# Self-attention reworked to score heads in pairs: query hi/lo layout, row-split score matmuls, and the order of softmax, transposes and weighing

A Trainium2 kernel in Tile, reviewed for correctness before it was run.

## The reference

~~~python
import jax
import jax.numpy as jnp
from jax import lax
import numpy as np
D_MODEL = 1024
BATCH = 1
SEQ = 512
DEPTH = 1
N_MEM = 256
GRID_W = 64
EPS = 1e-6
ATT_HEADS = 8
ATT_KV_HEADS = 2
ATT_HEAD_DIM = 64
ATT_Q_DIM = ATT_HEADS * ATT_HEAD_DIM
ATT_KV_DIM = ATT_KV_HEADS * ATT_HEAD_DIM
ATT_BLOCK = 128
ROPE_THETA = 10000.0
ROPE_PAIRS_PER_AXIS = ATT_HEAD_DIM // 4
HG_HEADS = 4
HG_HEAD_K = 128
HG_HEAD_V = 128
HG_KEY_DIM = HG_HEADS * HG_HEAD_K
HG_VAL_DIM = HG_HEADS * HG_HEAD_V
HG_CHUNK = 32
MIX_WIDTH = ATT_Q_DIM + HG_VAL_DIM
IN_SPLITS = (ATT_Q_DIM, ATT_KV_DIM, ATT_KV_DIM, HG_KEY_DIM, HG_KEY_DIM, HG_KEY_DIM, HG_VAL_DIM, HG_VAL_DIM)
N_IN = ATT_Q_DIM + 2 * ATT_KV_DIM + 3 * HG_KEY_DIM + 2 * HG_VAL_DIM
X_HEADS = 4
X_HEAD_DIM = D_MODEL // X_HEADS
D_FF = 2816
CONV_W = 3
kernel_name = "hymba_axial_gqa_hgrn2_sandwich_convffn"
def rmsnorm(x, g):
    xf = x.astype(jnp.float32)
    y = xf * lax.rsqrt(jnp.mean(xf * xf, axis=-1, keepdims=True) + EPS)
    return (y * g.astype(jnp.float32)).astype(x.dtype)
def split_columns(p, sizes):
    idx = np.cumsum(np.array(sizes))[:-1].tolist()
    return jnp.split(p, idx, axis=-1)
def axial_rope_tables(n):
    rows = n // GRID_W
    r, c = jnp.meshgrid(jnp.arange(rows), jnp.arange(GRID_W), indexing="ij")
    inv = jnp.power(ROPE_THETA, -jnp.arange(ROPE_PAIRS_PER_AXIS, dtype=jnp.float32) / ROPE_PAIRS_PER_AXIS)
    ang = jnp.concatenate([r.reshape(-1, 1).astype(jnp.float32) * inv,
                           c.reshape(-1, 1).astype(jnp.float32) * inv], axis=-1)
    return jnp.cos(ang), jnp.sin(ang)
def apply_rope(x, cos, sin):
    b, n, h, d = x.shape
    xp = x.reshape(b, n, h, d // 2, 2)
    x0, x1 = xp[..., 0], xp[..., 1]
    c = cos[None, :, None, :].astype(x.dtype)
    s = sin[None, :, None, :].astype(x.dtype)
    return jnp.stack([x0 * c - x1 * s, x0 * s + x1 * c], axis=-1).reshape(b, n, h, d)
def axial_gqa_attention(q, k, v):
    b, n = q.shape[0], q.shape[1]
    grp = ATT_HEADS // ATT_KV_HEADS
    nb = n // ATT_BLOCK
    qb = jnp.moveaxis(q.reshape(b, nb, ATT_BLOCK, ATT_KV_HEADS, grp, ATT_HEAD_DIM), 1, 0)
    scale = ATT_HEAD_DIM ** -0.5
    def one_block(qblk):
        s = jnp.einsum("bqhgd,bkhd->bhgqk", qblk, k).astype(jnp.float32) * scale
        p = jax.nn.softmax(s, axis=-1).astype(v.dtype)
        return jnp.einsum("bhgqk,bkhd->bqhgd", p, v)
    o = lax.map(one_block, qb)
    return jnp.moveaxis(o, 0, 1).reshape(b, n, ATT_Q_DIM)
def bidirectional_gated_scan(q, logf_fwd, logf_bwd, v):
    b, n, h, kd = q.shape
    vd = v.shape[-1]
    nc = n // HG_CHUNK
    def flip(a):
        return a[:, ::-1]
    qs = jnp.stack([q, flip(q)])
    lf = jnp.stack([logf_fwd, flip(logf_bwd)])
    vs = jnp.stack([v, flip(v)])
    ks = -jnp.expm1(lf)
    def to_chunks(a):
        a = a.reshape(2, b, nc, HG_CHUNK, h, a.shape[-1])
        return jnp.transpose(a, (2, 0, 1, 4, 3, 5))
    tri = jnp.tril(jnp.ones((HG_CHUNK, HG_CHUNK), dtype=bool))[:, :, None]
    def step(S, xs):
        qx, kx, vx, lx = xs
        bcum = jnp.cumsum(lx, axis=-2)
        diff = bcum[..., :, None, :] - bcum[..., None, :, :]
        dec = jnp.exp(jnp.where(tri, diff, -jnp.inf))
        a = jnp.einsum("...tk,...sk,...tsk->...ts", qx, kx, dec)
        o_intra = jnp.einsum("...ts,...sv->...tv", a, vx)
        o_inter = jnp.einsum("...tk,...kv->...tv", qx * jnp.exp(bcum), S)
        b_last = bcum[..., -1:, :]
        k_dec = kx * jnp.exp(b_last - bcum)
        S_new = jnp.exp(b_last[..., 0, :])[..., :, None] * S + jnp.einsum("...sk,...sv->...kv", k_dec, vx)
        return S_new, o_intra + o_inter
    S0 = jnp.zeros((2, b, h, kd, vd), jnp.float32)
    _, out = lax.scan(step, S0, (to_chunks(qs), to_chunks(ks), to_chunks(vs), to_chunks(lf)))
    out = jnp.transpose(out, (1, 2, 0, 4, 3, 5)).reshape(2, b, n, h, vd)
    return out[0] + flip(out[1])
def hgrn2_group(q, zf_fwd, zf_bwd, i_in, g, lb, out_g):
    b, n = q.shape[0], q.shape[1]
    def heads(a, d):
        return a.reshape(b, n, HG_HEADS, d)
    def log_forget(z, lb_dir):
        f = lb_dir + (1.0 - lb_dir) * jax.nn.sigmoid(z.astype(jnp.float32))
        return heads(jnp.log(f), HG_HEAD_K)
    qf = heads(jax.nn.silu(q.astype(jnp.float32)), HG_HEAD_K)
    o = bidirectional_gated_scan(qf, log_forget(zf_fwd, lb[0]), log_forget(zf_bwd, lb[1]),
                                 heads(i_in.astype(jnp.float32), HG_HEAD_V))
    o = rmsnorm(o, out_g).reshape(b, n, HG_VAL_DIM)
    return (o * jax.nn.silu(g.astype(jnp.float32))).astype(g.dtype)
def memory_cross_attention(h, m, wq, wkv, wo):
    b, n = h.shape[0], h.shape[1]
    nm = m.shape[1]
    q = (h @ wq).reshape(b, n, X_HEADS, X_HEAD_DIM)
    kv = (m @ wkv).reshape(b, nm, 2, X_HEADS, X_HEAD_DIM)
    k, v = kv[:, :, 0], kv[:, :, 1]
    s = jnp.einsum("bqhd,bkhd->bhqk", q, k).astype(jnp.float32) * (X_HEAD_DIM ** -0.5)
    p = jax.nn.softmax(s, axis=-1).astype(v.dtype)
    o = jnp.einsum("bhqk,bkhd->bqhd", p, v).reshape(b, n, X_HEADS * X_HEAD_DIM)
    return o @ wo
def conv_ffn(h, w_up, conv_w, conv_b, w_down):
    n = h.shape[1]
    u = h @ w_up
    half = CONV_W // 2
    up = jnp.pad(u, ((0, 0), (half, half), (0, 0)))
    acc = conv_b
    for j in range(CONV_W):
        acc = acc + up[:, j:j + n] * conv_w[j]
    gate, val = jnp.split(acc, 2, axis=-1)
    return (jax.nn.silu(gate) * val) @ w_down
def setup_inputs(seed: int = 0) -> dict:
    key = jax.random.key(seed)
    ks = jax.random.split(key, 22)
    f32 = jnp.float32
    L = DEPTH
    def nrm(k, shape, scale):
        return jax.random.normal(k, shape, f32) * scale
    def gain(k, shape):
        return 1.0 + nrm(k, shape, 0.05)
    return {
        "x": nrm(ks[0], (BATCH, SEQ, D_MODEL), 1.0),
        "mem": nrm(ks[1], (BATCH, N_MEM, D_MODEL), 1.0),
        "pre_mix_g": gain(ks[2], (L, D_MODEL)),
        "w_in": nrm(ks[3], (L, D_MODEL, N_IN), D_MODEL ** -0.5),
        "q_norm_g": gain(ks[4], (L, ATT_HEAD_DIM)),
        "k_norm_g": gain(ks[5], (L, ATT_HEAD_DIM)),
        "hg_lb": nrm(ks[6], (2, L + 1, HG_KEY_DIM), 0.5),
        "hg_out_norm_g": gain(ks[7], (L, HG_HEAD_V)),
        "w_out": nrm(ks[8], (L, MIX_WIDTH, D_MODEL), MIX_WIDTH ** -0.5),
        "post_mix_g": gain(ks[9], (L, D_MODEL)),
        "pre_x_g": gain(ks[10], (L, D_MODEL)),
        "mem_norm_g": gain(ks[11], (L, D_MODEL)),
        "w_xq": nrm(ks[12], (L, D_MODEL, D_MODEL), D_MODEL ** -0.5),
        "w_xkv": nrm(ks[13], (L, D_MODEL, 2 * D_MODEL), D_MODEL ** -0.5),
        "w_xo": nrm(ks[14], (L, D_MODEL, D_MODEL), D_MODEL ** -0.5),
        "post_x_g": gain(ks[15], (L, D_MODEL)),
        "pre_ffn_g": gain(ks[16], (L, D_MODEL)),
        "w_up": nrm(ks[17], (L, D_MODEL, 2 * D_FF), D_MODEL ** -0.5),
        "conv_w": nrm(ks[18], (L, CONV_W, 2 * D_FF), CONV_W ** -0.5),
        "conv_b": nrm(ks[19], (L, 2 * D_FF), 0.02),
        "w_down": nrm(ks[20], (L, D_FF, D_MODEL), D_FF ** -0.5),
        "post_ffn_g": gain(ks[21], (L, D_MODEL)),
    }
def reference(x, mem, pre_mix_g, w_in, q_norm_g, k_norm_g, hg_lb, hg_out_norm_g, w_out, post_mix_g,
              pre_x_g, mem_norm_g, w_xq, w_xkv, w_xo, post_x_g, pre_ffn_g, w_up, conv_w, conv_b,
              w_down, post_ffn_g):
    b, n = x.shape[0], x.shape[1]
    cos, sin = axial_rope_tables(n)
    lb_all = jnp.cumsum(jax.nn.softmax(hg_lb.astype(jnp.float32), axis=1), axis=1)
    for l in range(DEPTH):
        h = rmsnorm(x, pre_mix_g[l])
        aq, ak, av, hq, hf_fwd, hf_bwd, hi, hg = split_columns(h @ w_in[l], IN_SPLITS)
        aq = rmsnorm(aq.reshape(b, n, ATT_HEADS, ATT_HEAD_DIM), q_norm_g[l])
        ak = rmsnorm(ak.reshape(b, n, ATT_KV_HEADS, ATT_HEAD_DIM), k_norm_g[l])
        av = av.reshape(b, n, ATT_KV_HEADS, ATT_HEAD_DIM)
        att = axial_gqa_attention(apply_rope(aq, cos, sin), apply_rope(ak, cos, sin), av)
        rec = hgrn2_group(hq, hf_fwd, hf_bwd, hi, hg, lb_all[:, l], hg_out_norm_g[l])
        mixed = jnp.concatenate([att, rec], axis=-1) @ w_out[l]
        x = x + rmsnorm(mixed, post_mix_g[l])
        h = rmsnorm(x, pre_x_g[l])
        m = rmsnorm(mem, mem_norm_g[l])
        x = x + rmsnorm(memory_cross_attention(h, m, w_xq[l], w_xkv[l], w_xo[l]), post_x_g[l])
        h = rmsnorm(x, pre_ffn_g[l])
        x = x + rmsnorm(conv_ffn(h, w_up[l], conv_w[l], conv_b[l], w_down[l]), post_ffn_g[l])
    return x
_drawn_inputs = setup_inputs
def setup_inputs(seed=0):
    import zlib
    import numpy as np
    out = dict(_drawn_inputs(seed))
    spreads = {}
    factors = {'q_norm_g': 8.0, 'k_norm_g': 8.0, 'conv_b': 4.099, 'hg_lb': 2.879}
    for name, (base, spread) in spreads.items():
        noise = np.random.default_rng([zlib.crc32(name.encode()), seed]).standard_normal(out[name].shape)
        drawn = base * np.exp(spread * noise) if base else spread * noise
        out[name] = jnp.asarray(drawn.astype(out[name].dtype))
    for name, factor in factors.items():
        out[name] = (out[name] * factor).astype(out[name].dtype)
    return out
~~~

## The kernel before

This version passed the check below.

Parts that the change does not touch are left out, as marked.

~~~python
from collections import deque
from contextlib import ExitStack
import numpy as np
import concourse.bass as bass
import concourse.tile as tile
from concourse import mybir
F32 = mybir.dt.float32
F32R = mybir.dt.float32r
BF16 = mybir.dt.bfloat16
U8 = mybir.dt.uint8
ACT = mybir.ActivationFunctionType
ALU = mybir.AluOpType
AX = mybir.AxisListType
PSUM = bass.MemoryType.PSUM
P = 128
D = 1024
T = 512
NB = T // P
KC = D // P
M = 256
MB = M // P
FF = 2816
NF = FF // P
EPS = 1e-6
UP_S = (6, 8, 10, 12, 14, 16, 18)
N_MIX, N_WHOLE = 66, 110 - 2 * len(UP_S)
N_DOWN = N_WHOLE + 4 * len(UP_S)
N_UNITS = N_DOWN + 42
NP = NF // 2
GROUPS = ((0, 4), (4, 8), (8, NP))
PRODUCTS = (("w11", "b"), ("t2", "s"), ("t1", "c"), ("w22", "o"), ("t3", "s"), ("t4", "c"), ("w21", "b"))
SUMS = (("t1", "w11", "w12"), ("t3", "w22", "w12"), ("t2", "w22", "t1"), ("t4", "w21", "t2"))
BLOCKS = ("w11", "w12", "w21", "w22")
UP_PRODUCTS = (("w11", 0), ("w22", 1), ("t2", 0), ("w21", 1), ("t3", 1), ("t1", 0), ("t4", 0))
LAY_AHEAD, LOAD_AHEAD = 3, (7, 5)
SIDES_AT = (19, 20)
LOW_FROM = {"diag": 0, "side": 512}
SEEDS_AT = frozenset(range(28, 46)) | frozenset(range(60, 66))
ADDS_AT = frozenset(range(56, 62))
NEG_GROUP = frozenset((p, 1) for p in (2, 5, 6))
AHEAD = 3
HOLD_BLOCK = 4
TURN_STEP, MEM_TURN, UP_TURN = 0, (0, 4), (0, 2)
NEG_SCALAR = frozenset(range(9, 33))
NEG_POOL = frozenset(range(33, 42))
CORE_SHARE, ATT_LEAD = 53.0, 4.0
KEY_TURNS = {1: (0, 1), 2: (2, 3)}
WARM, SPREAD_STEP = 4, 2
LEVELS = (1, 2, 4, 8, 16, 32, 64)
ASK = 3
MIX_ORDER = (0, 2, 3, 1)
TMP_BUFS = {'ta': 4, 'th': 4, 'tq': 3}
# ... lines 53 to 55 left out
class Act:
    def __init__(self, hi, lo):
        self.hi, self.lo = hi, lo
    def get(self, kc, sl):
# ... lines 60 to 76 left out
def layer(tc, io, out):
    nc = tc.nc
    ctx = ExitStack()
    pool = lambda name, **k: ctx.enter_context(tc.tile_pool(name=name, **k))
# ... lines 81 to 90 left out
    def small():
        return sm.tile([P, 16], F32, name="small", tag="small")
    def bank(tag):
        return ps.tile([P, 512], F32, name="ps_" + tag, tag=tag)
    def big(shape, dt=F32):
        return b8.tile(shape, dt, name="big", tag="big")
    def tmp2(shape=(P, 512), dt=F32, tag="ta"):
        return t2.tile(list(shape), dt, name="tmp2", tag=tag, bufs=TMP_BUFS[tag])
    def tmp4(shape, dt=F32):
        return t4.tile(shape, dt, name="tmp4", tag="tmp4")
    def split(hi, lo, src, eng=None):
        nc.scalar.copy(hi, src)
        (eng or nc.vector).tensor_sub(lo, src, hi.bitcast(F32))
    def split_scaled(hi, lo, src, factor):
        nc.scalar.mul(hi, src, factor)
        nc.vector.scalar_tensor_tensor(out=lo, in0=src, scalar=factor, in1=hi.bitcast(F32), op0=ALU.mult,
# ... lines 107 to 130 left out
    def raw_room(i):
        if i < N_DOWN:
# ... lines 133 to 135 left out
            return rawp.tile([P, 1024], F32, name="raw", tag="raw")
        k = (i - N_DOWN) % 4
        if k < 2:
            return rawp.tile([P, 1024], F32, name="raw", tag="raw")
# ... lines 140 to 160 left out
    def add_blocks(kind, raw, ahead):
        if kind == "diag":
            both = vp.tile([P, 1024], F32, name="both", tag="vv")
# ... lines 164 to 174 left out
    def issue():
# ... lines 176 to 183 left out
        wh = wp.tile([P, 1024], F32R, name="wh", tag="wh")
        wl = wp.tile([P, 1024], F32R, name="wl", tag="wl")
# ... lines 186 to 205 left out
    def plan_sums(out_name, first_name, second_name, u):
        n = width(u).stop - width(u).start
        def seed():
            t = dram.tile([P, n + 32], F32, name="sum_%s_%d" % (out_name, u), tag="sum_%s_%d" % (out_name, u))[:, :n]
# ... lines 210 to 251 left out
    R = 8
# ... lines 253 to 312 left out
    MM = 0.216
    def proj_fm(act, n, tag, use):
        o = bank(tag)
        w = unit(8)
        for kc in range(8):
            mm3(o[:, :n], (w[0][:, kc, :], w[1][:, kc, :]), act.get(kc, slice(0, n)), kc == 0, kc == 7)
            if kc % 2 and kc < 7:
                yield 6 * MM * n / 512
        use(o)
        yield 6 * MM * n / 512
    def proj_tm(act, tags, use, n=512):
        o = [bank(t) for t in tags]
        nk = 1024 // n
        for j in range(8 // nk):
# ... lines 327 to 335 left out
    def res_step(o, act, b, j, w, first, last):
        for k in range(2):
            mm3(o, act.get(2 * j + k, blk(b)), (w[0][:, k, :], w[1][:, k, :]), first and k == 0, last and k == 1)
    def res_first(act, order, ready):
        y0 = [bank(t) for t in y_tags[0]]
        for i, j in enumerate(order):
            while not ready(j):
# ... lines 343 to 348 left out
    def res_second(act, order, y0, done):
        y1 = [bank(t) for t in y_tags[1]]
        hold[0] = taken[0] + 4
        ws = [unit(2) for _ in range(4)]
        got = [done[0](b, y0[b]) for b in range(NB)]
        turns = deque()
        for b in range(NB + 1):
            for i, j in enumerate(order):
                if b < NB:
                    res_step(y1[b], act, b, j, ws[i], i == 0, i == 3)
                if 1 < b < NB and i == TURN_STEP:
                    turns.popleft()()
            if b:
# ... lines 362 to 369 left out
    ident = const.tile([P, P], F32, name="ident")
    gcol = const.tile([P, KC], F32, name="gcol")
    ones = const.tile([P, P], F32, name="ones")
    nhalf = const.tile([P, 16], F32, name="nhalf")
    mark = const.tile([P, 1], F32, name="mark")
    warm = tmp2()
    xt = [big([P, 4, T]) for _ in range(2)]
    nc.scalar.dma_start(gcol, io["gx"])
    nc.gpsimd.memset(ones, 1.0)
# ... lines 379 to 383 left out
    raw = rawp.tile([P, 1024], F32, name="raw", tag="raw")
# ... lines 385 to 392 left out
    load_xt(6, 2)
    warm_ps = bank("b")
    for _ in range(WARM):
        nc.tensor.matmul(warm_ps[:, :256], ones, warm[:, :256], start=True, stop=True)
    hT = new_act()
    after = []
    def split_x(kc):
        src = xt[kc // 4][:, kc % 4, :]
        hi, lo = hT.get(kc, slice(0, T))
        cast = nc.scalar.mul(hi, src, gcol[:, kc:kc + 1]).ins
        rest = nc.vector.scalar_tensor_tensor(out=lo, in0=src, scalar=gcol[:, kc:kc + 1], in1=hi.bitcast(F32),
                                              op0=ALU.mult, op1=ALU.subtract).ins
        return cast, rest
# ... lines 406 to 408 left out
    def in_turn(make, *args):
        with ExitStack() as stack:
            for ins in after:
                stack.enter_context(tc.issue_after(ins))
            after[:] = make(*args)
    v_ps = [bank(t) for t in "soso"]
    xr = room_x()
    ws = []
    for j in range(4):
        if j >= 2:
            w_raw.append(load_w())
        wh = wp.tile([P, 1024], F32R, name="wh", tag="wh")
        wl = wp.tile([P, 1024], F32R, name="wl", tag="wl")
# ... lines 422 to 425 left out
        for k in range(2):
            kc = 2 * j + k
            for a, w in ((0, wh), (0, wl), (1, wh)):
                for b in range(NB):
                    nc.tensor.matmul(v_ps[b], hT.get(kc, blk(b))[a], w[:, half(k)],
                                     start=kc == 0 and a == 0 and w is wh, stop=kc == 7 and a == 1)
    nc.sync.dma_start(ident, io["ident"])
    for b in range(NB):
        nc.sync.dma_start(xr[b], io["x"][blk(b), :])
    ident_r = const.tile([P, P], F32R, name="ident_r")
# ... lines 436 to 439 left out
    rx = const.tile([P, 2 * NB], F32, name="rx")
    for b in range(NB):
        nc.scalar.activation(tmp4([P, D]), xr[b], ACT.Square, accum_out=rx[:, b:b + 1])
    r = rstd_of(rx[:, :NB], NB, D, rx[:, NB:])
    diag_r = tmp2((P, NB, P), tag="th")
    for b in range(NB):
        nc.vector.tensor_scalar(diag_r[:, b, :], ident, r[:, b:b + 1], None, op0=ALU.mult)
    r_bc = big([P, T])
    def spread_r():
        r_ps = bank("c")
        with tc.issue_after(last_mm[0]):
            for b in range(NB):
                nc.tensor.matmul(r_ps[:, blk(b)], ones, diag_r[:, b, :], start=True, stop=True)
        copied = nc.scalar.copy(r_bc, r_ps).ins
        hold[0] = N_UNITS
# ... lines 455 to 458 left out
    masks = const.tile([P, len(LEVELS), P], U8, name="masks")
    masks_f = tmp4([P, len(LEVELS), P])
    lbt = const.tile([P, 2, 2, 4], F32, name="lbt")
    og = const.tile([P, 1], F32, name="og")
    cw = const.tile([P, 2 * NF, 4], F32, name="cw")
    qkg = const.tile([P, 2, 64], F32, name="qkg")
# ... lines 465 to 472 left out
    lb = const.tile([P, 2, 4], F32, name="lb")
    oml = const.tile([P, 2, 4], F32, name="oml")
    lmx = const.tile([P, 2, 4], F32, name="lmx")
# ... lines 476 to 481 left out
    nc.vector.tensor_scalar(oml, lb, -1.0, 1.0, op0=ALU.mult, op1=ALU.add)
    v = big([P, NB, T])
    mix = Act([None] * 4, [None] * 4)
    def pair(act, i):
        t = big([P, 2, 2, T], F32R)
        act.hi[i], act.lo[i] = t[:, 0], t[:, 1]
    sg_box, heads, qkv, rec_done, last_gate = [], {}, {}, [0], [None]
    def put_v(b, o):
# ... lines 490 to 496 left out
    def put_sg(b, o):
        if not sg_box:
            sg_box.append(big([P, NB, T]))
        s = tmp2()
        nc.scalar.activation(s, o, ACT.Sigmoid, scale=r[:, b:b + 1])
# ... lines 502 to 504 left out
    def hgrn_in(h, between=()):
        qk = big([P, 2, 2, T])
        tt = big([P, 2048])
        q = tmp2(tag="tq")
        def put_q(z):
# ... lines 510 to 528 left out
    def hgrn_core(h):
        while h not in heads:
            yield None
        q, qk, tt = heads[h]
        room = big([P, 2048])
        a = room[:, 0:1024].rearrange("p (s w n) -> p s w n", s=NB, w=2)
        kt = room[:, 1024:1536].rearrange("p (s n) -> p s n", s=NB)
# ... lines 536 to 541 left out
        for side, to in ((1, kc), (0, qc)):
            (nc.vector.tensor_copy if (h, side) == (1, 0) else nc.scalar.copy)(
                to, pat(qk, side * 2 * T, [[2, T // 2], [T + 1, 2]]))
        o = bank("c").rearrange("p (b n) -> p b n", b=NB)
        for b in range(NB):
            nc.tensor.matmul(o[:, b, :], ksum[:, blk(b)], q[:, blk(b)], start=True, stop=True)
        nc.scalar.copy(diag, o)
        yield 1.0
        toff = 0
        for i, m in enumerate(LEVELS + (128, 256)):
            if m <= 64:
                if m > 1:
                    kc = tmp2(tag="th")
                    nc.scalar.copy(kc, pat(qk, 2 * T, [[2 * m, T // (2 * m)], [T + m, 2], [1, m]]))
                o = bank("c").rearrange("p (b n) -> p b n", b=NB)
                for b in range(NB):
                    nc.tensor.matmul(o[:, b, :], kc[:, blk(b)], qc[:, blk(b)] if m == 1 else
                                     pat(qk, b * P, [[2 * m, P // (2 * m)], [T + m, 2], [1, m]]),
                                     start=True, stop=True)
            elif m == 128:
                o = bank("c").rearrange("p (b n) -> p b n", b=NB)
                for sb in range(NB):
                    tb = sb ^ 1
                    nc.tensor.matmul(o[:, sb, :], qk[:, 1, sb % 2, blk(sb)], qk[:, 0, tb % 2, blk(tb)],
                                     start=True, stop=True)
            else:
                o = bank("c").rearrange("p (b n) -> p b n", b=NB)
                for sb in range(NB):
                    nc.tensor.transpose(o[:, sb, :], qk[:, 1, sb // 2, blk(sb)], ident)
                nc.scalar.copy(kt, o)
                yield 0.5
                o = bank("c")[:, :256].rearrange("p (g n) -> p g n", g=2)
                for sb in range(NB):
                    nc.tensor.matmul(o[:, sb // 2, :], kt[:, sb, :], v[:, sb, blk(h)],
                                     start=sb % 2 == 0, stop=sb % 2 == 1)
                nc.scalar.copy(st, o)
# ... lines 578 to 585 left out
            if m < 128:
                src = tt[:, toff:toff + 2 * nblk].rearrange("p (i two) -> p two i", two=2)
                toff += 2 * nblk
                nc.vector.tensor_mul(tt[:, toff:toff + nblk], src[:, 0, :], src[:, 1, :])
# ... lines 590 to 592 left out
            yield 1.0
        o = bank("c").rearrange("p (b n) -> p b n", b=NB)
        for tb in range(NB):
            nc.tensor.matmul(o[:, tb, :], a[:, tb, 0, :], v[:, tb, blk(h)], start=True, stop=False)
            nc.tensor.matmul(o[:, tb, :], a[:, tb ^ 1, 1, :], v[:, tb ^ 1, blk(h)], start=False, stop=False)
            nc.tensor.matmul(o[:, tb, :], qk[:, 0, tb // 2, blk(tb)], st[:, 1 - tb // 2, :], start=False, stop=True)
        on = tmp2((P, NB, P), tag="th")
        ss = small()
# ... lines 601 to 606 left out
        for b in range(NB):
            nc.vector.scalar_tensor_tensor(out=on[:, b, :], in0=o[:, b, :], scalar=r[:, b:b + 1],
                                           in1=sg_box[0][:, b, blk(h)], op0=ALU.mult, op1=ALU.mult)
        o = bank("c").rearrange("p (b n) -> p b n", b=NB)
        for b in range(NB):
            nc.tensor.transpose(o[:, b, :], on[:, b, :], ident)
        if h % 2 == 0:
            pair(mix, 2 + h // 2)
        split_scaled(*mix.get(4 + h, slice(0, T)), o.rearrange("p b n -> p (b n)"), og[:, 0:1])
        rec_done[0] += 1
        yield 0.5
    def rope_tables():
# ... lines 619 to 623 left out
        for i in range(2):
            nc.vector.tensor_mul(rope[:, 2 * i], cs[:, 0], qkg[:, None, i, :].to_broadcast([P, NB, 64]))
            gs = pat(qkg, i * 64 + 1, [[0, NB], [2, 32], [-1, 2]])
            nc.vector.tensor_tensor(out=rope[:, 2 * i + 1].rearrange("p b (i two) -> p b i two", two=2),
                                    in0=cs[:, 1].rearrange("p b (i two) -> p b i two", two=2), in1=gs, op=ALU.mult)
        return rope
    def norm_rope(z, nh, which, b):
        n = nh * 64
        rope = qkv["rope"]
        u = tmp2()
        nc.scalar.activation(u[:, :n], z, ACT.Square, scale=r[:, b:b + 1])
        ss = small()
        nc.vector.tensor_reduce(ss[:, :nh], u[:, :n].rearrange("p (h d) -> p h d", h=nh), axis=AX.X, op=ALU.add)
        rz = rstd_of(ss[:, :nh], nh, 64)
        xn = tmp2()
        x3 = xn[:, :n].rearrange("p (h d) -> p h d", h=nh)
        st = rope[:, 2 * which + 1, b, :]
        ss4 = st.rearrange("p (i two) -> p i two", two=2)[:, None].to_broadcast([P, nh, 32, 2])
        nc.vector.tensor_tensor(out=u[:, :n].rearrange("p (h i two) -> p h i two", h=nh, two=2),
                                in0=pat(z, 1, [[64, nh], [2, 32], [-1, 2]]), in1=ss4, op=ALU.mult)
        ct = rope[:, 2 * which, b, :][:, None, :].to_broadcast([P, nh, 64])
        nc.vector.tensor_tensor(out=x3, in0=z.rearrange("p (h d) -> p h d", h=nh), in1=ct, op=ALU.mult)
        nc.vector.tensor_add(xn[:, :n], xn[:, :n], u[:, :n])
        nc.vector.tensor_tensor(out=x3, in0=x3, in1=rz[:, :nh, None].to_broadcast([P, nh, 64]), op=ALU.mult)
        return x3
    def put_kv(b, z):
        vv = qkv["vv"]
        split_scaled(vv[:, b, :, 0, :], vv[:, b, :, 1, :], z[:, 128:256].rearrange("p (h d) -> p h d", h=2), r[:, b:b + 1])
        kr = norm_rope(z[:, 0:128], 2, 1, b)
        if "kd" not in qkv:
            qkv["kd"] = big([P, NB, 2, 2, 2, 64], F32R)
        kd = qkv["kd"][:, b]
        (nc.vector.tensor_copy if b == NB - 1 else nc.scalar.copy)(
            kd[:, :, 0], kr[:, :, None, :].to_broadcast([P, 2, 2, 64]))
        nc.vector.tensor_tensor(out=kd[:, :, 1], in0=kr[:, :, None, :].to_broadcast([P, 2, 2, 64]),
                                in1=kd[:, :, 0].bitcast(F32), op=ALU.subtract)
    def turn_k(b):
        o = bank(tm_tags[b]).rearrange("p (k n) -> p k n", k=4)
        kd4 = qkv["kd"][:, b].rearrange("p a b c d -> p (a b) (c d)")
        for i in range(4):
            nc.tensor.transpose(o[:, i, :].bitcast(F32R), kd4[:, i, :], ident_r)
        nc.scalar.copy(qkv["kT"][:, :, blk(b)], o)
    def load_tables():
        qkv["tables"] = big([P, 6, NB, 64])
        nc.scalar.dma_start(qkv["tables"][:, 4:6], io["rope"])
    def open_qkv():
        qkv["rope"] = rope_tables()
        qkv["kT"] = big([P, 4, T], F32R)
        qkv["vv"] = vp.tile([P, NB, 2, 2, 64], F32R, name="vv", tag="vv")
        qkv["qT"] = [big([P, 4, T], F32R) for _ in range(2)]
    def rope_q(b, z):
        qr = norm_rope(z, 8, 0, b)
        qs = tmp4([P, 8, 2, 64], F32R)
        split(qs[:, :, 0, :], qs[:, :, 1, :], qr)
        return qs.rearrange("p h a d -> p h (a d)")
    def turn_q(b, q3):
        for g in range(2):
            o = bank("c").rearrange("p (k n) -> p k n", k=4)
            for i in range(4):
                nc.tensor.transpose(o[:, i, :].bitcast(F32R), q3[:, 4 * g + i, :], ident_r)
            if g:
                nc.vector.tensor_copy(qkv["qT"][g][:, :, blk(b)], o)
            else:
                nc.scalar.copy(qkv["qT"][g][:, :, blk(b)], o)
    tm_tags = ("s", "s", "o", "o")
    kv = {}
    def mem_load():
        kv["g"], = gains("mem_norm_g", eng=nc.scalar)
        kv["rows"] = big([P, MB, D])
        for b in range(MB):
            nc.scalar.dma_start(kv["rows"][:, b, :], io["mem"][blk(b), :])
    def mem_norm():
        for b in range(MB):
            m = kv["rows"][:, b, :]
            r = row_rstd(m, tmp4([P, D]))
            for c in range(2):
                scale_rows(m, r, kv["g"], m, c)
    def mem_turn():
        kv["m"] = Act([big([P, 8, M], F32R)], [big([P, 8, M], F32R)])
        for b in range(MB):
            turn_in(kv["rows"][:, b, :], kv["m"], b, "so")
    def mix_projections():
        mem_load()
        load_tables()
        yield from proj_tm(hT, tm_tags, put_sg)
        yield from hgrn_in(1)
        mem_norm()
        yield from hgrn_in(2)
        mem_turn()
        open_qkv()
        zs, roped = {}, {}
        yield from proj_tm(hT, tm_tags, zs.__setitem__)
        def rope_job(b):
            return lambda: roped.__setitem__(b, rope_q(b, zs[b]))
        def turn_job(b):
            return lambda: turn_q(b, roped[b])
        jobs = [rope_job(0), rope_job(1)]
        for b in range(NB):
            jobs.append(turn_job(b))
            if b + 2 < NB:
                jobs.append(rope_job(b + 2))
        yield from hgrn_in(3, jobs)
        yield from proj_tm(hT, tm_tags, put_kv, 256)
    def cores():
        for h in range(3):
            yield from hgrn_core(h)
    for i, _ in enumerate(hgrn_in(0)):
        if i == SPREAD_STEP:
            spread_r()
    weave((mix_projections(), 100.0), (cores(), CORE_SHARE))
    kT, vv, qT = qkv["kT"], qkv["vv"], qkv["qT"]
    scaled = [0]
    def softmax(s, n, width):
        s3 = s.rearrange("p (n k) -> p n k", n=n)
        mx = small()
        nc.vector.tensor_reduce(mx[:, :n], s3, axis=AX.X, op=ALU.max, negate=True)
        e = tmp2((P, n, width), tag="tq")
        for i in range(n):
            nc.scalar.activation(e[:, i, :], s3[:, i, :], ACT.Exp, bias=mx[:, i:i + 1], accum_out=mx[:, 2 + i:3 + i])
        nc.vector.reciprocal(mx[:, 4:4 + n], mx[:, 2:2 + n])
        for i in range(n):
            scaled[0] += 1
            if scaled[0] % 3:
                nc.scalar.mul(e[:, i, :], e[:, i, :], mx[:, 4 + i:5 + i])
            else:
                nc.vector.tensor_scalar(e[:, i, :], e[:, i, :], mx[:, 4 + i:5 + i], None, op0=ALU.mult)
        return e
    att_done, turned = [0], [False]
    def attention():
        probs, pts, atts = {}, {}, {}
        def scores(i):
            h, qb = divmod(i, 4)
            s = bank("s")
            for c in range(2):
                nc.tensor.matmul(s, qT[h // 4][:, h % 4, blk(qb)], kT[:, 2 * (h // 4) + c, :],
                                 start=c == 0, stop=c == 1)
            probs[i] = softmax(s, 1, 512)
        def turn(i):
            if i % 4 == 0:
                pts[i // 4] = [big([P, 4, T], F32R) for _ in range(2)]
            (hi, lo), e = pts[i // 4], probs.pop(i)
            o = bank("o").rearrange("p (k n) -> p k n", k=4)
            for c in range(4):
                nc.tensor.transpose(o[:, c, :], e[:, 0, blk(c)], ident)
            split(hi[:, :, blk(i % 4)], lo[:, :, blk(i % 4)], o)
        def weigh(h):
            pt = pts.pop(h)
            if h % 2 == 0:
                atts[h // 2] = tmp2()
            att = atts[h // 2]
            o = bank("o")
            for c in range(4):
                for j in range(2):
                    nc.tensor.matmul(o, vv[:, c, h // 4].rearrange("p a d -> p (a d)"), pt[j][:, c, :],
                                     start=c + j == 0, stop=c == 3 and j == 1)
            low, high = slice(0, 64), slice(64, 128)
            dst, oth = (low, high) if h % 2 == 0 else (high, low)
            nc.scalar.copy(att[dst, :], o[oth, :])
            nc.vector.tensor_add(att[dst, :], o[dst, :], att[dst, :])
            if h % 2:
                if h % 4 == 1:
                    pair(mix, h // 4)
                split(*mix.get(h // 2, slice(0, T)), att)
                att_done[0] += 1
        n = 8 * NB
        yield ATT_LEAD
        while not turned[0]:
            yield None
        for i in range(n + 3):
            if i < n:
                scores(i)
            if 2 <= i <= n + 1:
                turn(i - 2)
            if i % 4 == 2 and i > 4:
                weigh(i // 4 - 1)
            yield 1.1
    def put_kx(c):
        def put(o):
            split(*kv["k"].get(c, slice(0, M)), o[:, :M])
        return put
    def put_vx(c):
        t = big([P, 2, MB, T], F32R)
        kv["v", c] = Act([t[:, 0]], [t[:, 1]])
        def put(b, o):
            split(*kv["v", c].get(b, slice(0, T)), o)
        return put
    def attention_filler():
        kv["k"] = Act([None] * 2, [None] * 2)
        for c in range(8):
            if c % 4 == 0:
                t = big([P, 2, 4, M], F32R)
                kv["k"].hi[c // 4], kv["k"].lo[c // 4] = t[:, 0], t[:, 1]
            for step in proj_fm(kv["m"], M, "b", put_kx(c)):
                yield step
                turned[0] = c > max(KEY_TURNS)
            for b in KEY_TURNS.get(c, ()):
                turn_k(b)
        yield from proj_tm(kv["m"], "bb", put_vx(0))
        kv["y0"] = yield from res_first(mix, MIX_ORDER, lambda j: rec_done[0] == 4 if j >= 2 else att_done[0] >= 2 * j + 2)
    weave((hgrn_core(3), 22.0), (attention(), 46.0), (attention_filler(), 52.0))
    x = load_x()
    g_post, g_pre = gains("post_mix_g", "pre_x_g")
    hT = new_act()
    turns = res_second(mix, MIX_ORDER, kv["y0"], between(x, g_post, g_pre, hT))
    for n, _ in enumerate(proj_tm(kv["m"], "ss", put_vx(1))):
        if n in MEM_TURN:
            turns.popleft()()
    kx = kv["k"]
    qx, ox = Act([None] * 4, [None] * 4), Act([None] * 4, [None] * 4)
    asked, heads_done = [0], [0]
    def put_qx(c):
        def put(o):
            hi, lo = qx.get(c, slice(0, T))
            nc.scalar.mul(hi, o, 0.0625)
            nc.vector.scalar_tensor_tensor(out=lo, in0=o, scalar=0.0625, in1=hi.bitcast(F32),
                                           op0=ALU.mult, op1=ALU.subtract)
        return put
    def queries():
        for c in range(8):
            if c % 2 == 0:
# ... lines 844 to 847 left out
    def cross():
        probs, pts = {}, {}
        def scores(i):
            h, g = divmod(i, 2)
            s = bank("s")
            for j in range(2):
                for c in range(2):
                    mm3(s[:, j * 256:j * 256 + 256], qx.get(2 * h + c, blk(2 * g + j)),
                        kx.get(2 * h + c, slice(0, M)), c == 0, c == 1)
            probs[i] = softmax(s, 2, 256)
        def turn(i):
            h, g = divmod(i, 2)
            if g == 0:
                pts[h] = big([P, 2, MB, T], F32R)
            pt, e = pts[h], probs.pop(i)
            o = bank("o").rearrange("p (k n) -> p k n", k=2)
            for c in range(MB):
                for j in range(2):
                    nc.tensor.transpose(o[:, c, blk(j)], e[:, j, blk(c)], ident)
            cs = slice(g * 256, g * 256 + 256)
            split(pt[:, 0, :, cs], pt[:, 1, :, cs], o)
        def weigh(h):
            pt = pts.pop(h)
            pair(ox, h)
            for c in range(2):
                o = bank("o")
                for i in range(MB):
                    mm3(o, kv["v", h // 2].get(i, blk(2 * (h % 2) + c)), (pt[:, 0, i, :], pt[:, 1, i, :]), i == 0, i == MB - 1)
                split(*ox.get(2 * h + c, slice(0, T)), o)
            heads_done[0] += 1
        n = 8
        for i in range(n + 4):
            while i < n and asked[0] < min(8, 2 * (i // 2) + ASK):
                yield None
            if i < n:
                scores(i)
            if 2 <= i <= n + 1:
                turn(i - 2)
            if i >= 4 and i % 2 == 0:
                weigh((i - 4) // 2)
            yield 2.2
    weave((queries(), 58.0), (cross(), 34.0))
# ... lines 890 to 892 left out
    acts, sides, gates, last_act = [], [], {}, [None]
    half_t = [slice(0, 256), slice(256, 512)]
    def group_sides(g):
        n = GROUPS[g][1] - GROUPS[g][0]
        even, odd = acts[g]
        t = big([P, 2, 4, 256])
        sides.append(t)
        nc.vector.tensor_sub(t[:, 0, :n], even[:, :n, half_t[1]], odd[:, :n, half_t[1]])
        nc.vector.tensor_sub(t[:, 1, :n], even[:, :n, half_t[0]], t[:, 0, :n])
        nc.vector.tensor_sub(even[:, :n, half_t[1]], even[:, :n, half_t[1]], even[:, :n, half_t[0]])
    def left_side(p, g):
# ... lines 904 to 909 left out
        else:
            src = (odd if p >= 5 else even)[:, :n, half_t[p in (4, 5)]]
        t = big([P, 2, 4, 256], F32R)
        hi, lo = t[:, 0, :n], t[:, 1, :n]
        if (p, g) in NEG_GROUP:
            nc.scalar.copy(hi, src)
            nc.gpsimd.tensor_scalar(lo, hi.bitcast(F32), -1.0, 0.0, op0=ALU.mult, op1=ALU.add)
            nc.gpsimd.dma_start(lo, src, accum_op=ALU.add)
        else:
            split(hi, lo, src)
        return hi, lo
    order = [(p, g) for p in range(7) for g in range(3)]
    laid = {}
# ... lines 923 to 925 left out
    def conv(c, i, u):
# ... lines 927 to 936 left out
        else:
            if i % 8 == 0:
                acts.append([big([P, 4, T]) for _ in range(2)])
                if i == 16:
                    for c2 in range(2):
                        nc.gpsimd.dma_start(acts[2][c2][:, 3, :], rows_bc(io["post_ffn_g"][half(c2)], 512))
            nc.vector.tensor_mul(acts[-1][i % 2][:, i // 2 % 4, :], gates.pop(i), a)
            if i in SIDES_AT:
                group_sides(SIDES_AT.index(i))
# ... lines 946 to 949 left out
    ws = [unit(8) for _ in first]
    us = [bank(up_tags[n]) for n in range(4)]
    for part in range(2):
        cols = slice(part * 256, part * 256 + 256)
        for n in range(4):
            for kc in range(8):
# ... lines 956 to 958 left out
            elif n in UP_TURN:
                turns.popleft()()
    fulls = [big([P, 4, T]) for _ in range(2)]
    wide = [big([P, 2, 4, 256]) for _ in range(2)]
    s1, s2, s3, s4 = wide[0][:, 0], wide[0][:, 1], wide[1][:, 0], wide[1][:, 1]
    (a11, a21), (a12, a22) = [[f[:, :, t] for t in half_t] for f in fulls]
    sums_of_h = [(t[:, 0], t[:, 1]) for t in (big([P, 2, 4, 256], F32R) for _ in range(4))]
    of_h = [(s1, a21, a22), (s2, a11, s1), (s3, a21, a11), (s4, a12, s2)]
    def full_h(k):
        nc.vector.tensor_add(fulls[k], hT.hi[k].bitcast(F32), hT.lo[k].bitcast(F32))
    def sum_of_h(k):
        o, i0, i1 = of_h[k]
        nc.vector.tensor_sub(o, i0, i1)
        split(*sums_of_h[k], o)
    h1, h2 = [(hT.hi[k], hT.lo[k]) for k in range(2)]
    near, far = half_t
    left_h = {"w11": (h1, near), "t2": (sums_of_h[1], slice(0, 256)), "t1": (sums_of_h[0], slice(0, 256)),
              "w22": (sums_of_h[3], slice(0, 256)), "t3": (sums_of_h[2], slice(0, 256)), "w21": (h2, near),
              "t4": (h2, far)}
    tag_at = [0]
    def next_bank():
        tag_at[0] += 1
        return bank(up_tags[(tag_at[0] - 1) % 4])
    def strassen_pair(i):
        g, m, n = next_bank(), next_bank(), next_bank()
        place = {"w11": (g, near), "t2": (m, far), "t1": (m, near), "w22": (n, near), "t3": (n, far),
                 "w21": (g, near), "t4": (g, far)}
        two, more, val = tmp2(tag="th"), tmp2(tag="th"), tmp2(tag="tq")
        for k, (name, at_w) in enumerate(UP_PRODUCTS):
            if k % 2 == 0:
                w = take()
            (hi, lo), cols = left_h[name]
            o, at = place[name]
            o = o[:, at]
            for kc in range(4):
                wc = slice(at_w * 512 + kc * P, at_w * 512 + kc * P + P)
                mm3(o, (w[0][:, wc], w[1][:, wc]), (hi[:, kc, cols], lo[:, kc, cols]), kc == 0 and name != "w21",
                    kc == 3, name == "w21")
            if name == "w11":
                nc.scalar.copy(two[:, near], o)
            elif name == "t2":
                nc.vector.tensor_sub(two[:, far], o, two[:, near])
            elif name == "t3":
                nc.vector.tensor_add(more[:, far], o, two[:, far])
            elif name == "t1":
                nc.vector.tensor_add(more[:, near], o, two[:, far])
                nc.vector.tensor_tensor(out=val.rearrange("p (a t) -> p a t", a=2),
                                        in0=n.rearrange("p (a t) -> p a t", a=2),
# ... lines 1007 to 1011 left out
    for i in range(2, NF):
        if i in UP_S:
            strassen_pair(i)
        else:
            for c in range(2):
                o = next_bank()
                w = unit(8)
                for kc in range(8):
                    mm3(o, (w[0][:, kc, :], w[1][:, kc, :]), hT.get(kc, slice(0, T)), kc == 0, kc == 7)
                conv(c, i, o)
                if i == 2:
                    full_h(c)
                elif i == 3:
                    sum_of_h(2 * c)
                    sum_of_h(2 * c + 1)
    assert not seeds and not adds
    def out_part(ss, y, i, cols, last, tag="ta"):
        n = cols.stop - cols.start
# ... lines 1030 to 1037 left out
    def products(y, p, j, w, b):
        hi, lo = laid[p, j // 4]
        ac, wc = (slice(None), j % 4, blk(b)), half(j % 2)
        mm3(y[b], (hi[ac], lo[ac]), (w[0][:, wc], w[1][:, wc]), j == 0 and p < 6, j == NP - 1, p == 6)
    def finish(b, ss, done):
        for i, part in enumerate(done):
            residual_add(ss, part, x[b])
            (nc.sync, nc.scalar)[i % 2].dma_start(out[blk(b), part[1]], x[b][:, part[1]])
    rows = [small() for _ in range(NB)]
    parts = [[] for _ in range(NB)]
    last = NP - 6
    for p, (_, tag) in enumerate(PRODUCTS):
        y = [bank(tag) for _ in range(2)] if p < 6 else y_first
        for j in range(NP if p < 6 else last):
            if j % 4 == 0:
# ... lines 1053 to 1057 left out
        if p == 0:
            y_first, y1, u = y, tmp4([P, 2, 512]), tmp4([P, 2, 512])
            for b in range(2):
                nc.scalar.copy(y1[:, b], y[b])
# ... lines 1062 to 1068 left out
        elif p == 3:
            for b in range(2):
                c12 = tmp2(tag="tq")
                nc.vector.tensor_add(c12, y[b], v2[b])
                parts[b].append(out_part(rows[b], c12, 0, half(1), False, "th"))
        elif p == 4:
            for b in range(2):
                nc.vector.tensor_add(u[:, b], y[b], u[:, b])
                nc.vector.tensor_add(v2[b], y[b], v2[b])
                parts[2 + b].append(out_part(rows[2 + b], v2[b], 0, half(1), False))
        elif p == 5:
            for b in range(2):
                nc.vector.tensor_sub(u[:, b], y[b], u[:, b])
                parts[2 + b].append(out_part(rows[2 + b], u[:, b], 1, half(0), True))
                finish(2 + b, rows[2 + b], parts[2 + b])
    ws = {}
    for j in range(last, NP):
        ws[j] = take() if j % 2 == 0 else ws.get(j - 1, w)
    for b in range(2):
        for j in range(last, NP):
            products(y, 6, j, ws[j], b)
        parts[b].append(out_part(rows[b], y[b], 1, half(0), True, "th"))
        finish(b, rows[b], parts[b])
    assert taken[0] == N_UNITS
    ctx.close()
# ... lines 1094 to 1149 left out
def kernel(**inputs):
# ... lines 1151 to 1169 left out
    for name, arr in arrays.items():
        arr = np.ascontiguousarray(arr)
        feed[f"in_{name}_dram"] = arr
        io[name] = nc.dram_tensor(f"in_{name}_dram", arr.shape, mybir.dt.from_np(arr.dtype), kind="ExternalInput").ap()
    out = nc.dram_tensor("out_0_dram", (T, D), F32, kind="ExternalOutput").ap()
# ... lines 1175 to 1179 left out
~~~

## The change

The query tile is laid out so that each transposed block holds two heads, one per 64-partition half, with the high and low parts in separate tiles. Scores for a head pair are then K=64 matmuls on the two row halves of the array, writing two PSUM banks. Three products (hi·hi, hi·lo, lo·hi) replace the former four. The attention generator is re-paced so that the turns and weighings of a pair fall between the score steps.

~~~diff
--- before.py
+++ after.py
@@ -672,11 +672,11 @@
         qkv["vv"] = vp.tile([P, NB, 2, 2, 64], F32R, name="vv", tag="vv")
         qkv["qT"] = [big([P, 4, T], F32R) for _ in range(2)]
     def rope_q(b, z):
         qr = norm_rope(z, 8, 0, b)
-        qs = tmp4([P, 8, 2, 64], F32R)
-        split(qs[:, :, 0, :], qs[:, :, 1, :], qr)
-        return qs.rearrange("p h a d -> p h (a d)")
+        qs = tmp4([P, 2, 8, 64], F32R)
+        split(qs[:, 0], qs[:, 1], qr)
+        return qs.rearrange("p a (h two) d -> p (a h) (two d)", two=2)
     def turn_q(b, q3):
         for g in range(2):
             o = bank("c").rearrange("p (k n) -> p k n", k=4)
             for i in range(4):
@@ -751,18 +751,22 @@
     att_done, turned = [0], [False]
     def attention():
         probs, pts, atts = {}, {}, {}
         def scores(i):
-            h, qb = divmod(i, 4)
-            s = bank("s")
-            for c in range(2):
-                nc.tensor.matmul(s, qT[h // 4][:, h % 4, blk(qb)], kT[:, 2 * (h // 4) + c, :],
-                                 start=c == 0, stop=c == 1)
-            probs[i] = softmax(s, 1, 512)
-        def turn(i):
+            n, qb = divmod(i, 4)
+            both = [bank("s") for _ in range(2)]
+            for a, c in ((0, 0), (0, 1), (1, 0)):
+                for k in range(2):
+                    rows = slice(64 * k, 64 * k + 64)
+                    nc.tensor.matmul(both[k], qT[a][rows, n, blk(qb)], kT[rows, 2 * (n // 2) + c, :],
+                                     start=a + c == 0, stop=a == 1)
+            for k in range(2):
+                probs[i, k] = softmax(both[k], 1, 512)
+        def turn(i, k):
+            h = 2 * (i // 4) + k
             if i % 4 == 0:
-                pts[i // 4] = [big([P, 4, T], F32R) for _ in range(2)]
-            (hi, lo), e = pts[i // 4], probs.pop(i)
+                pts[h] = [big([P, 4, T], F32R) for _ in range(2)]
+            (hi, lo), e = pts[h], probs.pop((i, k))
             o = bank("o").rearrange("p (k n) -> p k n", k=4)
             for c in range(4):
                 nc.tensor.transpose(o[:, c, :], e[:, 0, blk(c)], ident)
             split(hi[:, :, blk(i % 4)], lo[:, :, blk(i % 4)], o)
@@ -784,19 +788,28 @@
                 if h % 4 == 1:
                     pair(mix, h // 4)
                 split(*mix.get(h // 2, slice(0, T)), att)
                 att_done[0] += 1
-        n = 8 * NB
+        n = 4 * NB
         yield ATT_LEAD
         while not turned[0]:
             yield None
-        for i in range(n + 3):
+        for i in range(n + 1):
+            if i > 0:
+                turn(i - 1, 0)
             if i < n:
                 scores(i)
-            if 2 <= i <= n + 1:
-                turn(i - 2)
+            yield 1.1
+            if i > 0:
+                turn(i - 1, 1)
             if i % 4 == 2 and i > 4:
-                weigh(i // 4 - 1)
+                weigh(i // 2 - 3)
+            yield 1.1
+            if i % 4 == 2 and i > 4:
+                weigh(i // 2 - 2)
+        yield 1.1
+        for h in (6, 7):
+            weigh(h)
             yield 1.1
     def put_kx(c):
         def put(o):
             split(*kv["k"].get(c, slice(0, M)), o[:, :M])
~~~

## The check

The check is the build for the chip, then a run in the instruction-level simulator with its race detector on. The run must end, and the outputs must be finite and agree with the reference within bounds. The ways it can end:

A. it passes
B. a data race: two accesses to the same memory (SBUF, PSUM or DRAM) that nothing orders, a PSUM bank conflict among them
C. a semaphore race: a wait that different increments can meet, or an increment or clear that is not ordered with a wait and can change what the wait sees
D. deadlock or hang: instructions wait on each other for ever, whether the build finds the cycle, the simulator stops, or the run times out
E. NaN or inf turns up in an output or on the way
F. wrong values: finite, but they differ from the reference by more than the check allows
G. a read of memory that was never written or still holds another tile's data, or an access out of bounds
H. the build refuses the kernel: no space, an operand or instruction that the hardware rules do not allow, or a check of the builder such as low-precision accumulation
I. the chip stops the program with an error

## The review, before the run

**Layout, safe.** `qs` is now `[P, 2, 8, 64]`. The rearrange gives index `a*4 + h'`, with heads 2h' and 2h'+1 side by side. `turn_q` reads `q3[:, 4 * g + i, :]`, so `qT[g]` holds part g and pair i. `kd` duplicates each key in both halves, so `kT[rows, 2 * (n // 2) + c, :]` matches either head, and the KV head n//2 equals (2n+k)//4.

**Numerics, safe.** Only lo·lo is dropped. `start=a + c == 0` and `stop=a == 1` fire once per bank.

**PSUM scores, safe.** The row tiles at partitions 0 and 64 write different `s` banks. Matching operand starts at 0 and 64 are legal row positions by the Trainium skill's tensor-engine page. `softmax` empties both banks before the next pair needs them.

**`tq`, 3 slots, fits.** `turn(i - 1, 0)` precedes `scores(i)`, so the live tiles are (i-1,1), (i,0) and (i,1). Head 3's `q` is read early in `hgrn_core(3)`.

**Indices, safe.** `weigh` runs 0,1 at i=6, 2,3 at i=10, 4,5 at i=14, then 6,7. Each follows its four turns. `att_done` reaches 2 somewhat later than before, which only makes `res_first` wait.

**`big` slots, least trusted.** Each `pts[h]` is two 8 KiB tiles. Before, `turn(4h+4)` opened the next head just before `weigh(h)`, so at most four were live. If slots were short, `weigh(h)` could still use the second `o` bank and free two.

Now `turn(4, 0)` and `turn(4, 1)` at i=5 open `pts[2]` and `pts[3]`. `pts[0]` and `pts[1]` stay live until `weigh` at i=6. That makes eight.

Other `big` tiles still needed then, granting that `hgrn_core(3)` has released all of its own:
- two `mix` pairs from the recurrent heads
- `kT`: 1
- `qT`: 2, and both now span all heads
- `kv["m"]`: 2
- `kv["k"]`: 2, the second written near filler 12.3/52 = 0.24, ahead of `pts[3]` near 16.1/46 = 0.35

That is 9 + 8 = 17. By i=13, `mix` pair 0 and `kv["v", 0]` make it 11 + 8 = 19.

**How many slots exist.** The pool line is hidden, but it can be bounded.
- Late in `hgrn_in(3)` the live tiles are `hT` 4, `r_bc`, `v`, `sg`, two `mix`, `tables`, `m` 2, `qT` 2, `qk`, `tt`: about 16, so there must be about 16 slots.
- Late in the old attention, four `mix`, `m` 2, one `qT`, `kT`, `k` 2, `v0` and four `pts` make 15.
- The skill's SBUF page gives about 208 KiB usable per partition. `res_second` holds four `wh`/`wl` pairs (32 KiB), `TMP_BUFS` takes 22, two `tmp4` tiles 8, `vv` 4, and constants and small tiles about 5. Raw buffers need at least 4. That totals 75 KiB, so at most 16 slots of 8 KiB fit.

**What follows at 16 slots.** `pts[3]` gets its hi tile but not lo. In `turn(4, 1)`, `split` stalls at `tensor_sub(lo, ...)` and keeps one `o` bank. `turn(5, 0)` passes through the other bank. `turn(5, 1)` then takes that bank and stalls on the same lo tile.

`weigh(0)` comes next in the `o` order and needs a bank, and there are two (`"soso"`). Only `weigh(0)` can release `pts[0]`. So lo waits for `weigh(0)`, and `weigh(0)` waits for a bank held by lo's writers. `kv["m"]`, `mix`, `kT` and `qT` are all released later than this. The cycle closes, and the build's scheduler should report it.

**Other suspicions.** Tile orders the conflicting accesses here, so a race is unlikely. No new tile is read before it is written: `pts` blocks are all filled before `weigh`. A builder rule against F32R with 64 rows starting at partition 64 is a small risk.

Chances: A 8%, B 1%, C 1%, D 82%, E 1%, F 2%, G 1%, H 4%, I 0%.

Forecast: D

## The result

The version deadlocked.

~~~text
DeadlockException: Deadlock detected!
Tile big_2421 (needed by I-2428, InstTensorCopy from kernel.py::102) is waiting for a slot of tag 'big' (without tag= or offset=, a tile's tag is its name) of pool 'b8' (bufs=16); all of that tag's slots are held by big_1120, big_1121, big_1159, big_1161, big_1162, big_1537, big_1863, big_2069, big_2070, big_2098, big_2099, big_2159, big_2368, big_2369, big_666, big_779.
Tile ps_o_2493 (needed by I-2494, InstMatmult from kernel.py::781) is waiting for a slot of tag 'o' of pool 'ps' (bufs=2); all of that tag's slots are held by ps_o_2423, ps_o_2485.
Tile tmp2_2565 (needed by I-2566, InstActivation from kernel.py::742) is waiting for a slot of tag 'tq' of pool 't2' (bufs=3); all of that tag's slots are held by tmp2_2467, tmp2_2473, tmp2_2559.
Tile ps_s_2611 (needed by I-2613, InstMatmult from kernel.py::760) is waiting for a slot of tag 's' of pool 'ps' (bufs=2); all of that tag's slots are held by ps_s_2550, ps_s_2610.
Tile wh_2926 (needed by I-2928, InstTensorCopy from kernel.py::189) is waiting for a slot of tag 'wh' (without tag= or offset=, a tile's tag is its name) of pool 'wp' (bufs=4); all of that tag's slots are held by wh_2590, wh_2667, wh_2726, wh_2841.
Tile raw_3159 (needed by I-3160, InstDMACopy from kernel.py::159) is waiting for a slot of tag 'raw' (without tag= or offset=, a tile's tag is its name) of pool 'rawp' (bufs=2); all of that tag's slots are held by raw_2924, raw_3040.
If the tiles on a line above must be live at the same time, raise bufs= for their tag or give some of them another tag.
  line 1188, in kernel: with tile.TileContext(nc) as tc:
~~~

## The repair

A later version passed the same check. Against the failing version:

~~~diff
--- before.py
+++ after.py
@@ -788,31 +788,30 @@
                 if h % 4 == 1:
                     pair(mix, h // 4)
                 split(*mix.get(h // 2, slice(0, T)), att)
                 att_done[0] += 1
         n = 4 * NB
         yield ATT_LEAD
         while not turned[0]:
             yield None
         for i in range(n + 1):
+            if i % 4 == 1 and i > 4:
+                weigh(i // 2 - 2)
             if i > 0:
                 turn(i - 1, 0)
             if i < n:
                 scores(i)
             yield 1.1
+            if i % 4 == 1 and i > 4:
+                weigh(i // 2 - 1)
             if i > 0:
                 turn(i - 1, 1)
-            if i % 4 == 2 and i > 4:
-                weigh(i // 2 - 3)
             yield 1.1
-            if i % 4 == 2 and i > 4:
-                weigh(i // 2 - 2)
-        yield 1.1
         for h in (6, 7):
             weigh(h)
             yield 1.1
     def put_kx(c):
         def put(o):
             split(*kv["k"].get(c, slice(0, M)), o[:, :M])
         return put
     def put_vx(c):
         t = big([P, 2, MB, T], F32R)
~~~

## Why

**The fault.** The paired loop opens two new heads' probability tiles while the previous two heads still hold theirs. The `weigh` that would free them comes later in the code and needs an `o` bank that the stalled turns are holding.

**Code order.** `turn(i, k)` allocates two `big` tiles for head `2 * (i // 4) + k` when `i % 4 == 0`. `weigh(h)` makes the last reads of `pts[h]`.
- Trip 1: `turn(0, 0)` opens `pts[0]`, then `turn(0, 1)` opens `pts[1]`.
- Trip 5: `turn(4, 0)` opens `pts[2]`, then `turn(4, 1)` opens `pts[3]`.
- Trip 6: `turn(5, 0)`, `scores(6)`, `turn(5, 1)`, then `weigh(i // 2 - 3)`, which is `weigh(0)`. `weigh(1)` follows after a yield.

So `pts[3]` is asked for before any head has been weighed. The old loop opened at most one new head's tiles before each weigh, so at most four were live; here eight are asked for.

**The tool's numbers.** Tiles and instructions share one counter.
- A turn that opens a head takes 9 numbers and `scores` takes 20. `big_2069`/`big_2070` to `big_2098`/`big_2099` is exactly 29, so these are `pts[0]` and `pts[1]`.
- `big_2368`/`big_2369` is the next pair, `pts[2]`.
- In `turn(4, 1)`, `big_2421` is the first tile of `pts[3]`. The second is 2422, the bank is `ps_o_2423`, the transposes are 2424–2427, and I-2428 is the first copy of `split`, `nc.scalar.copy(hi, src)`.
- `ps_o_2485` is the bank of `turn(5, 1)`: transposes 2486–2489, split 2490–2491. Then `weigh(0)` takes its `atts` tile (2492), `ps_o_2493`, and its matmul I-2494.

**The cycle.** Six `pts` tiles and ten others fill `bufs=16`.
- I-2428 waits for a `big` slot, and `ps_o_2423` cannot be released until that copy reads it.
- `turn(5, 0)` writes `pts[2]`, which has its slots, so it passes.
- `turn(5, 1)` writes `pts[3]` and holds `ps_o_2485`.
- `weigh(0)`, later in code, needs a third `o` bank out of two. It is what would free `pts[0]`.

**The other lines.** `tmp2_2467` and `tmp2_2473` are the results of `scores(6)`. Their turns come after `weigh(0)` in the `o` order, so they stay held. `scores(7)` then lacks its second `tq` tile (2565), and `scores(8)` its second `s` bank (2611). The `wh` and `raw` lines fit a stalled weight stream, but their path is not counted out here.

**The repair.** The new conditions `if i % 4 == 1 and i > 4:` do the work. At trip 5, `weigh(i // 2 - 2)` is `weigh(0)` and stands before `turn(4, 0)`. `weigh(i // 2 - 1)` is `weigh(1)` and stands before `turn(4, 1)`. Trips 9 and 13 do the same for heads 2–5.

Each moved weigh has its four turns behind it, the last at trips 4, 8 and 12. Its bank now comes before those of the turns that need its slots, so it no longer waits on them. At most two heads' tiles, four slots, must be live together.

This is a cure: no pool was enlarged and no check was relaxed. Removing the two old `weigh` conditions is part of the move. The dropped `yield 1.1` before the tail loop looks like pacing only. The `qs` layout, the three products and the row halves stayed and passed.

**Not settled.** `big_1159`, `big_1161` and `big_1162` fit `kT` and `qT` in `open_qkv` order, and `big_1120`/`big_1121` fit `kv["m"]`. The five single tiles 666, 779, 1537, 1863 and 2159 are not named one by one here. Two `mix` pairs and two `kv["k"]` tiles would account for four of them.

## On a chip

No harm on a chip, because no program comes out: the exception is raised in the build, at `with tile.TileContext(nc) as tc:`. It is not a mere objection either, since in this code order 16 `big` slots and two `o` banks admit no schedule. This rests on the tool message and the code.

## The review in hindsight

The forecast and the cycle were right. The deciding step was to place `turn(4, 0)` and `turn(4, 1)` at trip 5 against `weigh(0)` at trip 6. The review counted eight `pts` tiles and then asked whether `weigh(0)` could still get one of two `o` banks. It also bounded the hidden pool at 16 slots, which the message confirms as `bufs=16`.

One detail was off. The step "That is 9 + 8 = 17" led to "`pts[3]` gets its hi tile but not lo." The message lists ten other holders, and the waiter is I-2428 at line 102, the hi copy. The nine rested on the stated assumption that `hgrn_core(3)` had released everything. The tenth tile is not identified here. The cycle is the same with hi in place of lo.

The `tq` item, "fits", holds for a moving loop. Its line in the message is downstream of the `o` jam.

## What to carry to other kernels

When a loop is changed to handle items in pairs, recount the tiles that live across trips at the trip where the next pair opens, and compare the sum, other holders of the same tag included, with the tag's slots. Put the work that makes the last reads of the old tiles before the work that first writes the new ones. If it must come after, check that it can still get every other resource, such as a PSUM bank, while the writers are stalled; two stalled writers fill a tag of two banks. In a deadlock message, tile and instruction numbers can be counted out against the code to separate the cycle from the queues behind it.
